# A change to a kernel

A Trainium2 kernel in raw Bass. Each change is traced through the code before it is run; then its result is given, and at the end why.

## The inputs

From the reference program:

~~~python
D_MODEL = 1024
BATCH = 1
SEQ = 256
DEPTH = 2
N_A = DEPTH // 2
N_B = DEPTH - N_A
POOL_WINDOWS = (2, 4, 8, 16)
POOL_GROUP = D_MODEL // len(POOL_WINDOWS)
N_HEADS = 16
HEAD_DIM = 64
N_KV_GROUPS = 4
HEADS_PER_GROUP = N_HEADS // N_KV_GROUPS
CMP_STRIDE = 16
CMP_LEN = 2 * CMP_STRIDE
CMP_HIDDEN = 128
SLC_BLOCK = 64
N_SELECT = 16
WINDOW = 512
Q_BLOCK = 64
N_BRANCH = 3
ROPE_THETA = 500000.0
ROT_DIM = HEAD_DIM // 4
D_FF = 2816
CONV_W = 3
PLE_DIM = 256
EPS = 1e-6
NEG = -1e30
FORCE_SCORE = 1e4
GRID_W = 64
CTX_LEN = 256
N_MOD = 6
SSD_HEADS = 16
SSD_HEAD_DIM = 64
SSD_INNER = SSD_HEADS * SSD_HEAD_DIM
SSD_GROUPS = 4
SSD_STATE = 128
SSD_CONV = 5
SSD_CHUNK = 128
SSD_BC = SSD_GROUPS * SSD_STATE
SSD_CONV_DIM = SSD_INNER + 2 * SSD_BC
SSD_STATE_COLS = SSD_CONV_DIM + 2 * SSD_HEADS
CF_CH = 1024
CF_KERNEL = 31
AB_IN = SSD_INNER + SSD_STATE_COLS + 2 * CF_CH
AB_OUT = SSD_INNER + CF_CH
HG_HEADS = 8
HG_DK = 128
HG_DV = D_MODEL // HG_HEADS
HG_KEY = HG_HEADS * HG_DK
def setup_inputs(seed=0):
    out = dict(first_inputs(seed))
    for name, value in second_inputs(seed + 1).items():
        if name != "x":
            out[name + "_2"] = value
    return out
def setup_inputs(seed=0):
    import zlib
    import numpy as np
    out = dict(_drawn_inputs(seed))
    spreads = {}
    factors = {'cmp_pos_k': 4.206,
     'cf_dw_b_2': 3.074,
     'cf_ln_b_2': 3.688,
     'hg_lb_2': 19.452,
     'norm_kv': 2.987,
     'ssd_conv_b_2': 3.086}
    for name, (base, spread) in spreads.items():
        noise = np.random.default_rng([zlib.crc32(name.encode()), seed]).standard_normal(out[name].shape)
        drawn = base * np.exp(spread * noise) if base else spread * noise
        out[name] = jnp.asarray(drawn.astype(out[name].dtype))
    for name, factor in factors.items():
        out[name] = (out[name] * factor).astype(out[name].dtype)
    return out
~~~

## The kernel

This version passes the check below. Parts that the changes do not touch are left out, as marked.

~~~python
from contextlib import ExitStack, contextmanager
import numpy as np
import concourse.bass as bass
from concourse import mybir
F32 = mybir.dt.float32
F32R = mybir.dt.float32r
BF16 = mybir.dt.bfloat16
I32 = mybir.dt.int32
U32 = mybir.dt.uint32
ALU = mybir.AluOpType
ACT = mybir.ActivationFunctionType
AX = mybir.AxisListType
P = 128
D = 1024
KD = D // P
T = 256
# ... lines 17 to 21 left out
WINDOWS = (2, 4, 8, 16)
# ... lines 23 to 30 left out
KF = DFF // P
# ... lines 32 to 38 left out
class Kit:
# ... lines 40 to 44 left out
        self.ps = ctx.enter_context(nc.psum_tensor("ps", [P, 8, 512], F32))
# ... lines 46 to 55 left out
    def refill(self, sp, first, count, used, per=1, mult=1, base=0):
        count = max(0, min(count, self.n_slots - RING - first))
        rounds = count // RING
        def one(s, i):
# ... lines 60 to 72 left out
        at = n % RING
# ... lines 74 to 87 left out
        mm = pe.matmul(k.ps[:, NORM_BANK, 0:n], k.ones[:, :], k.sq[:, t, 0:n], start=(t == 0), stop=(t == KD - 1))
# ... lines 89 to 121 left out
def pool_mixer(k, x, gain, scale, rcount_in):
    nc = k.nc
    first = k.take(2)
    with ExitStack() as local:
        hp = local.enter_context(nc.sbuf_tensor("pool_h", [P, KD, MAXWIN + T], F32))
        wa = local.enter_context(nc.sbuf_tensor("pool_wa", [P, KD, MAXWIN + T], F32))
        wb = local.enter_context(nc.sbuf_tensor("pool_wb", [P, KD, MAXWIN + T], F32))
        u = local.enter_context(nc.sbuf_tensor("pool_u", [P, KD, T], F32))
        rcount = local.enter_context(nc.sbuf_tensor("pool_rcount", [P, len(WINDOWS), T], F32))
        with stage_semaphores(nc, "pool", *NORM_SEMS, "loaded", "u_ready", "mixed") as sems, \
# ... lines 132 to 141 left out
            def _(dve):
# ... lines 143 to 147 left out
                src, gt = hp, KD // len(WINDOWS)
                for gi, w in enumerate(WINDOWS):
                    dst, t0 = (wa, wb)[gi % 2], gi * gt
# ... lines 151 to 156 left out
                    dve.tensor_tensor(u[:, t0:t0 + gt, :], u[:, t0:t0 + gt, :], hp[:, t0:t0 + gt, MAXWIN:],
                                      ALU.subtract).then_inc(u_ready, 1)
                    src = dst
# ... lines 160 to 164 left out
            def _(pe):
                norm_tensor(k, pe, norm, T)
                for s in range(2):
                    w = k.slot(pe, first + s)
                    for gg in range(2):
                        pe.wait_ge(u_ready, 2 * s + gg + 1)
# ... lines 171 to 181 left out
def conv_ffn(k, x, gain, taps, name):
# ... lines 183 to 187 left out
    WB = 4
# ... lines 189 to 191 left out
    with ExitStack() as local:
# ... lines 193 to 202 left out
        with stage_semaphores(nc, name, *NORM_SEMS, "x_rounded", "x_split", "rounded", "h_split", "used", "w_rounded", "w_split",
# ... lines 204 to 216 left out
                def matmul(out, u, t, xt, start, stop):
                    return product_of_parts(pe, out, (w_hi[:, u % WB, t, :], w_lo[:, u % WB, t, :]), xt, start, stop)
# ... lines 219 to 251 left out
            def _(act):
                def split(u):
                    if u < UNITS:
                        if u >= WB:
                            act.wait_ge(used, u - WB + 1)
                        act.copy(w_hi[:, u % WB], k.slot(act, first + u)).then_inc(w_rounded, 1)
# ... lines 258 to 274 left out
                for p in range(KF):
# ... lines 276 to 282 left out
                    for half in range(2):
                        ch = p + half * KF
                        act.activation(y[:, p % YB, half], product(p, half), ACT.Identity,
                                       scale=taps[:, ch:ch + 1, 2], bias=taps[:, ch:ch + 1, 3]).then_inc(based, 1)
# ... lines 287 to 296 left out
            def _(dve):
                def split(u):
                    if u < UNITS:
                        dve.wait_ge(w_rounded, u + 1)
                        dve.tensor_tensor(w_lo[:, u % WB], k.ring[:, (first + u) % RING], w_hi[:, u % WB], ALU.subtract
                                          ).then_inc(w_split, 1)
# ... lines 303 to 309 left out
                def split_h(t):
                    dve.wait_ge(rounded, t + 1)
                    dve.tensor_tensor(h_lo[:, t, :], k.h[:, t, 0:T], h_hi[:, t, :], ALU.subtract).then_inc(h_split, 1)
# ... lines 313 to 328 left out
                def scale(p):
                    dve.wait_ge(used, 2 * p + 2)
                    dve.tensor_tensor(v[:, p % YB, :, :], k.ps[:, p % BANKS, :].rearrange("p (h t) -> p h t", h=2),
                                      k.rstd[:, 0:T].unsqueeze(1).broadcast_to([P, 2, T]), ALU.mult).then_inc(scaled, 1)
                    dve.drain()
                scale(0)
                for p in range(KF):
# ... lines 336 to 338 left out
                    for back in (1, 2):
                        for half in range(2):
                            ch = p + half * KF
# ... lines 342 to 355 left out
                    dve.tensor_tensor(hid[:, 1, p], y[:, p % YB, 0], hid[:, 0, p], ALU.subtract).then_inc(hidden, 1)
# ... lines 357 to 362 left out
def ple(k, x, gain, p_in, name, context=None, scale=None):
    nc = k.nc
    KP = PLE // P
    WB, GB = 3, 3
    proj_slots, gate_slots = k.take(2), k.take(KD)
    order = [gate_slots + 1, gate_slots + 2, proj_slots, proj_slots + 1] + [gate_slots + m for m in range(3, KD)]
    own, other = slice(T, T2), slice(0, T)
    BEFORE = KD // 2 if context is not None else 1
    with ExitStack() as local:
# ... lines 372 to 379 left out
        with stage_semaphores(nc, name, "loaded", "p_rounded", "p_split", "x_scaled", "x_rounded", "x_split", "squared", "summed",
# ... lines 381 to 449 left out
            def _(act):
                def cast(i):
                    if i >= WB:
                        act.wait_ge(used, i - WB + 1)
                    act.copy(w_hi[:, i % WB], k.slot(act, order[i])).then_inc(w_rounded, 1)
# ... lines 455 to 512 left out
            def _(dve):
                def split(i):
                    dve.wait_ge(w_rounded, i + 1)
                    dve.tensor_tensor(w_lo[:, i % WB], k.ring[:, order[i] % RING], w_hi[:, i % WB], ALU.subtract).then_inc(w_split, 1)
                def apply_root(m):
                    if m:
                        dve.wait_ge(used, order.index(gate_slots + m) + 1)
# ... lines 520 to 533 left out
                for t in range(KD):
                    dve.wait_ge(x_rounded, t + 1)
                    dve.tensor_tensor(x_lo[:, t, :], k.h[:, t, own], x_hi[:, t, :], ALU.subtract).then_inc(x_split, 1)
# ... lines 537 to 542 left out
                dve.tensor_tensor(pt_lo[:, :, :], pt[:, :, :], pt_hi[:, :, :], ALU.subtract).then_inc(p_split, 1)
# ... lines 544 to 565 left out
def nsa(k, x, gain_kv, gain_q, pos, rope, gate_w_in, cmp_w1_in, cmp_small_in, masks_in, modulated):
# ... lines 567 to 573 left out
    with local:
# ... lines 575 to 578 left out
        with ExitStack() as tmp:
            def tb(name, shape, dtype=F32):
                return tmp.enter_context(nc.sbuf_tensor(name, shape, dtype))
# ... lines 582 to 614 left out
            CROSS, OUT, S1, S0, T0 = 0, 1, 2, 4, 6
            with stage_semaphores(nc, "nsa", "normed", "loaded", "w1_loaded", "cleared", "q_normed", "used", "angled", "sined",
# ... lines 617 to 659 left out
                def _(pe):
# ... lines 661 to 669 left out
                    def cross_keys(r):
# ... lines 671 to 673 left out
                        pe.matmul(k.ps[:, OUT, 0:T], turn, k_raw[:, r % 2, :], start=True, stop=True).then_inc(k_crossed, 1)
# ... lines 675 to 820 left out
                def _(act):
# ... lines 822 to 847 left out
                    def exps(m):
# ... lines 849 to 851 left out
                        act.activation(own, own, ACT.Exp).then_inc(c_expd, 1)
# ... lines 853 to 885 left out
                def _(dve):
# ... lines 887 to 975 left out
                    def weigh(m):
# ... lines 977 to 1002 left out
                        dve.tensor_tensor(own, own, total[:, :, :, 0].rearrange("p q h -> p h q").unsqueeze(3)
                                          .broadcast_to([P, 2, QT, NCMP]), ALU.mult).then_inc(weighted, 1)
                    def keep_out(m):
                        dve.wait_ge(mixed, m + 1)
                        dve.tensor_copy(attn[:, m, :], k.ps[:, OUT, 0:T]).then_inc(out_kept, 1)
# ... lines 1008 to 1098 left out
    at = {}
    def put(name, arr):
        at[name] = (sum(c.shape[1] for c in cl), arr.shape[1])
# ... lines 1102 to 1129 left out
    for row in (0, HD):
# ... lines 1131 to 1148 left out
TT = T2 // P
SH, SP_, SG, SN = 16, 64, 4, 128
SREP = SH // SG
XBC = (SH * SP_ + 2 * SG * SN) // P
# ... lines 1153 to 1156 left out
GH, GC = 8, 64
NCH = T // GC
EXPERTS, EGROUPS, EPG, TOPK = 16, 4, 4, 2
# ... lines 1160 to 1184 left out
        at = j * MOD_RUN
        if at % D == 0:
            of = w(at // D)
        mm = pe.matmul(k.ps[j * MOD_CG:(j + 1) * MOD_CG, bank, :], padded[:, t, :], of[:, at % D:at % D + MOD_RUN],
                       start=(t == 0), stop=(t == KD - 1))
# ... lines 1190 to 1192 left out
        mm = pe.transpose(k.ps[:, bank, q * P:(q + 1) * P], rows[:, q * P:(q + 1) * P], k.ident[:, :])
# ... lines 1194 to 1197 left out
        tiles = slice(third * 16 + q, (third + 1) * 16, 4)
        of = k.ps[:, bank, q * P:(q + 1) * P].rearrange("p (j r) -> p j r", r=MOD_CG)[:, :, 0:2]
# ... lines 1200 to 1231 left out
    of = ap[:, t, j * T:(j + 1) * T]
    return of.rearrange("p (w r) -> p r w", r=ROWS) if by_column and j else of
def token_order(k, t, j, by_column):
    of = k.h[:, t, j * T:(j + 1) * T]
# ... lines 1236 to 1274 left out
def even_in(k, x, col, first_gain, gain, shift, zs, xbc, dt, late_u, cond, padded, mod_bias, mods, weights, gains):
# ... lines 1276 to 1290 left out
    with ExitStack() as local:
        def sb(name, shape, dtype=F32):
            return local.enter_context(nc.sbuf_tensor(f"even_{name}", shape, dtype))
        WB = 3
# ... lines 1295 to 1300 left out
        with stage_semaphores(nc, "even_in", "first_normed", "made", "rounded", "h_split", "used", "w_rounded", "w_split",
# ... lines 1302 to 1379 left out
                def split(g):
                    if g < 2 * NM:
                        n, half = divmod(g, 2)
                        act.wait_ge(used, g + 1)
                        act.copy(w_hi[:, g % WB].rearrange("p a f -> p (a f)"),
                                 k.slot(act, at_slot[n])[:, half * HALF:(half + 1) * HALF, :].rearrange("p a f -> p (a f)")
                                 ).then_inc(w_rounded, 1)
# ... lines 1387 to 1458 left out
            def _(dve):
                def split(g):
                    if g < 2 * NM:
                        n, half = divmod(g, 2)
                        dve.wait_ge(w_rounded, g + 1)
                        dve.tensor_tensor(w_lo[:, g % WB], k.ring[:, at_slot[n] % RING, half * HALF:(half + 1) * HALF, :],
                                          w_hi[:, g % WB], ALU.subtract).then_inc(w_split, 1)
# ... lines 1466 to 1558 left out
def ssd(k, col, tri, dt, late_u, zs, xbc):
# ... lines 1560 to 1572 left out
        j, m, of = pooled[i], LATE_POOLED, late_u[:, LATE_POOLED - LATE_ALONE, :]
# ... lines 1574 to 1583 left out
    with ExitStack() as local:
# ... lines 1585 to 1593 left out
        to_end = sb("to_end", [P, TT, 2, SH])
# ... lines 1595 to 1609 left out
        with stage_semaphores(nc, "ssd", "a_ready", "la_ready", "cleared", "turned", "kept", "sums", "across", "rounded", "ended",
# ... lines 1611 to 1618 left out
            def _(pe):
# ... lines 1620 to 1648 left out
                def back(u):
# ... lines 1650 to 1654 left out
                    def places(h):
# ... lines 1656 to 1681 left out
                pe.matmul(k.ps[:, 7, 0:TT * 2 * SH], k.ones[:, :], la_flat, start=True, stop=True).then_inc(sums, 1)
# ... lines 1683 to 1699 left out
            def _(pool):
# ... lines 1701 to 1705 left out
                def weigh(i):
# ... lines 1707 to 1710 left out
                    pool.tensor_tensor(heads(xw[:, i % 2, :]), heads(xdt[:, i % 2, :]),
                                       to_end[:, c, d, :].unsqueeze(2).broadcast_to([P, SH, SP_]), ALU.mult).then_inc(xw_made, 1)
# ... lines 1713 to 1733 left out
            def _(act):
# ... lines 1735 to 1742 left out
                act.activation(aneg[:, :], col("a_log"), ACT.Exp).then_inc(a_ready, 1)
# ... lines 1744 to 1759 left out
                act.activation(cdec[:, :, :, :], cdec[:, :, :, :], ACT.Exp).then_inc(decayed, 1)
                for i in range(4, EARLY):
                    late_tap(i)
                for u, (s, d, c, g) in enumerate(units):
# ... lines 1764 to 1769 left out
                    if s:
                        ex = act.activation(ce[:, u % 2].rearrange("p h l -> p (h l)"), k.ps[:, 2 + u % 2, :], ACT.Exp)
# ... lines 1772 to 1776 left out
            def _(dve):
                pieces = [(j, part) for j in cf_order()[LATE_FROM:] for part in range(2)]
                def late_taps(count):
                    for j, part in pieces[:count]:
                        o, i = list(tap_parts(late_u[:, 0, :], cf[:, LATE_ALONE], j))[part]
# ... lines 1782 to 1785 left out
                def spread(i):
# ... lines 1787 to 1789 left out
                    dve.tensor_tensor(heads(xdt[:, i % 2, :]), heads(xs_tok[:, c, :]),
                                      dt4[:, c, d, :].unsqueeze(2).broadcast_to([P, SH, SP_]), ALU.mult).then_inc(xdt_made, 1)
                def front(u):
                    s, d, c, g = units[u]
                    dve.wait_ge(expd, u + 1)
                    if s:
                        dve.tensor_tensor(ce[:, u % 2], ce[:, u % 2], cf_[:, g, c * P:(c + 1) * P].unsqueeze(1).broadcast_to([P, SREP, P]),
                                          ALU.mult)
                    dve.tensor_tensor(seg[:, u % 2], seg[:, u % 2],
                                      k.ps[:, 4 + u % 2, 0:P].unsqueeze(1).broadcast_to([P, SREP, P]), ALU.mult).then_inc(mixed, 1)
# ... lines 1800 to 1830 left out
                dve.tensor_tensor(la[:, :, :, :].rearrange("p t d h -> p t (d h)"), dt[:, :, :],
                                  aneg[:, :].unsqueeze(1).broadcast_to([P, TT, 2 * SH]), ALU.mult).then_inc(la_ready, 1)
# ... lines 1833 to 1835 left out
                dve.tensor_scalar(never[:, :, :], tri[:, :, :], 1.0, -NEG, ALU.subtract, ALU.mult)
                late_taps(5)
                for d in range(2):
# ... lines 1839 to 1841 left out
                    lw = dve.tensor_tensor(ac_t[low, :, :].rearrange("p c l -> p (c l)"), k.ps[own, 5, :],
                                           ac_t[own, :, :].rearrange("p c l -> p (c l)"), ALU.subtract)
                lw.then_inc(rows_made, 1)
                dve.wait_ge(sums, 1)
                flat = [a[:, :, :, :].rearrange("p t d h -> p (t d h)") for a in (acum, to_end, nacum, cdec)]
# ... lines 1847 to 1850 left out
                dve.tensor_tensor(flat[1], flat[3], flat[0], ALU.subtract).then_inc(ended, 1)
# ... lines 1852 to 1870 left out
def even_out(k, x, col, zs, cf, gate, late):
# ... lines 1872 to 1875 left out
    HALF, WB, BANKS, NS = TILES // 2, 3, 4, 2 * KD
    Z_BANK, MEAN_BANK, C_BANK = 7, 6, 5
    with ExitStack() as local:
# ... lines 1879 to 1884 left out
        with stage_semaphores(nc, "even_out", "w_rounded", "w_split", "used", "z_squared", "z_rounded", "z_split", "z_summed",
# ... lines 1886 to 1933 left out
                def split(g):
                    if g < 2 * NS:
                        n, half = divmod(g, 2)
                        if g >= WB:
                            act.wait_ge(used, g - WB + 1)
                        act.copy(w_hi[:, g % WB].rearrange("p a f -> p (a f)"),
                                 k.slot(act, first + n)[:, half * HALF:(half + 1) * HALF, :].rearrange("p a f -> p (a f)")
                                 ).then_inc(w_rounded, 1)
# ... lines 1942 to 1970 left out
            def _(dve):
                def split(g):
                    if g < 2 * NS:
                        n, half = divmod(g, 2)
                        dve.wait_ge(w_rounded, g + 1)
                        dve.tensor_tensor(w_lo[:, g % WB], k.ring[:, (first + n) % RING, half * HALF:(half + 1) * HALF, :],
                                          w_hi[:, g % WB], ALU.subtract).then_inc(w_split, 1)
# ... lines 1978 to 1993 left out
                for t in range(KD):
                    dve.wait_ge(z_rounded, t + 1)
                    dve.scalar_tensor_tensor(zs_lo[:, t, :], zs[:, t, :], gain[:, t:t + 1], zs_hi[:, t, :],
                                             ALU.mult, ALU.subtract).then_inc(z_split, 1)
# ... lines 1998 to 2022 left out
                for t in range(KD):
                    dve.wait_ge(c_rounded, t + 1)
                    dve.tensor_tensor(cf_lo[:, t, :], cf[:, t, :], cf_hi[:, t, :], ALU.subtract).then_inc(c_split, 1)
# ... lines 2026 to 2051 left out
def moe_route(k, x, segs, gain, shift, router_w, router_b, name, n, tt_n, comb, place, chosen, late, most, rows, rows_hbm):
# ... lines 2053 to 2055 left out
    with ExitStack() as local:
# ... lines 2057 to 2063 left out
        with stage_semaphores(nc, f"{name}_route", *NORM_SEMS, "made", "ready", "routed", "scored", "picked", "placed",
# ... lines 2065 to 2109 left out
            def _(dve):
# ... lines 2111 to 2120 left out
                tt_(sel[:, :, :, :].rearrange("p t g e -> p t (g e)"), score[:, :, :, :].rearrange("p t g e -> p t (g e)"),
                    router_b.unsqueeze(1).broadcast_to([P, tt_n, EXPERTS]), ALU.add)
# ... lines 2123 to 2132 left out
                gs = wk[4].rearrange("p (t g) -> p t g", g=EGROUPS)
                isg = wk[5].rearrange("p (t g) -> p t g", g=EGROUPS)
                dve.tensor_reduce(top[:, 0, :], gs, AX.X, ALU.max)
                dve.drain()
                tt_(isg, gs, top[:, 0, :].unsqueeze(2).broadcast_to([P, tt_n, EGROUPS]), ALU.is_equal)
                dve.memset(top[:, 1, :], 1.0)
                dve.drain()
                for g in range(EGROUPS):
                    tt_(isg[:, :, g], isg[:, :, g], top[:, 1, :], ALU.mult)
                    tt_(top[:, 1, :], top[:, 1, :], isg[:, :, g], ALU.subtract)
# ... lines 2143 to 2154 left out
                tt_(c4, r4, wk[5].unsqueeze(2).broadcast_to([P, G, EPG]), ALU.mult)
# ... lines 2156 to 2161 left out
                tt_(comb[:, :, :], rank[:, :, :, :].rearrange("p t g e -> p t (g e)"),
                    top[:, 3, :].unsqueeze(2).broadcast_to([P, tt_n, EXPERTS]), ALU.mult)
# ... lines 2164 to 2172 left out
def moe_experts(k, name, tt_n, first, comb, place, chosen, pick, share, slot_number, tok_number, rows_hbm, y_hbm):
    nc = k.nc
    GU = KD
    with ExitStack() as local:
        def sb(nm, shape, dtype=F32):
            return local.enter_context(nc.sbuf_tensor(f"{name}_{nm}", shape, dtype))
        WB = 4
# ... lines 2180 to 2185 left out
        own = sb("own", [P, 2, KD, P], F32R)
# ... lines 2187 to 2193 left out
        with stage_semaphores(nc, f"{name}_experts", "tok_made", "selected", "idx_summed", "idx_made", "got_even", "got_odd",
# ... lines 2195 to 2213 left out
            def _(sp):
                count = EXPERTS if first + EXPERTS * RING + RING <= k.n_slots else EXPERTS - 1
                def one(s, e):
# ... lines 2217 to 2219 left out
                with sp.Fori(0, count) as e:
                    for s in range(RING):
                        one(s, e)
                if count < EXPERTS:
                    for s in range(k.n_slots - first - EXPERTS * RING):
                        one(s, EXPERTS - 1)
# ... lines 2226 to 2306 left out
                def split(e, *steps):
                    for j in steps:
                        act.wait_ge(used, step(e, j) + 1)
                        act.copy(w_hi[:, j % WB].rearrange("p h f -> p (h f)"),
                                 k.slot(act, first + GU + j, e).rearrange("p a f -> p (a f)")).then_inc(w_rounded, 1)
# ... lines 2312 to 2353 left out
            def _(dve):
# ... lines 2355 to 2361 left out
                def split(e, *steps):
                    for j in steps:
                        dve.wait_ge(w_rounded, step(e, j) + 1)
                        dve.tensor_tensor(w_lo[:, j % WB].rearrange("p h f -> p (h f)"),
                                          k.ring[:, (first + GU + j) % RING].rearrange("p a f -> p (a f)"),
                                          w_hi[:, j % WB].rearrange("p h f -> p (h f)"), ALU.subtract).then_inc(w_split, 1)
                def split_own(e, half):
                    dve.wait_ge(own_rounded, e * 2 + half + 1)
                    part = slice(half * 4, (half + 1) * 4)
                    dve.tensor_tensor(own[:, 1, part, :].rearrange("p a f -> p (a f)"), k.ps[:, TURN_IN + half, :],
                                      own[:, 0, part, :].rearrange("p a f -> p (a f)"), ALU.subtract).then_inc(own_split, 1)
# ... lines 2373 to 2375 left out
                def pick_rows():
                    ok, at, rest, mine = [wk[:, i] for i in range(4)]
                    far = float(2 * EXPERTS * P)
                    def over(ap):
                        return ap.unsqueeze(2).broadcast_to([P, tt_n, EXPERTS])
                    dve.scalar_tensor_tensor(ok, place[:, :, :], P - 0.5, chosen[:, :, :], ALU.is_lt, ALU.mult)
                    dve.scalar_tensor_tensor(at, slot_number[:, 0:EXPERTS].unsqueeze(1).broadcast_to([P, tt_n, EXPERTS]), float(P),
# ... lines 2383 to 2388 left out
                    dve.scalar_tensor_tensor(rest, ok, far, at, ALU.mult, ALU.subtract)
# ... lines 2390 to 2399 left out
                    dve.tensor_tensor(mine, mine, at, ALU.subtract)
                    dve.drain()
                    dve.tensor_reduce(share[:, 1, :], mine, AX.X, ALU.add)
                def turn(e, s, i, looped=False):
# ... lines 2404 to 2407 left out
                    if down:
# ... lines 2409 to 2411 left out
                        dve.tensor_tensor(hid_t[:, 1].rearrange("p a f -> p (a f)"), k.ps[:, TURN_HID, :],
                                          hid_t[:, 0].rearrange("p a f -> p (a f)"), ALU.subtract).then_inc(hid_split, 1)
# ... lines 2414 to 2447 left out
def moe_combine(k, x, segs, gate, name, tt_n, pick, share, rows, y_hbm):
# ... lines 2449 to 2451 left out
    with stage_semaphores(nc, f"{name}_combine", "scaled", "mixed", "turned", *[f"got{t}" for t in range(tt_n)]) as sems, \
# ... lines 2453 to 2455 left out
        def _(pool):
            for tt in range(tt_n):
                for c, to in enumerate((rows, other)):
# ... lines 2459 to 2476 left out
        def _(dve):
            for j, s in enumerate(segs):
# ... lines 2479 to 2487 left out
def moe_late(k, x, segs, gate, name, n, tt_n, first, late, fullest):
    nc = k.nc
    with ExitStack() as local:
# ... lines 2491 to 2496 left out
        with stage_semaphores(nc, name, "read", "spread", "diag_made", "product", "gated", "hidden", "down", "added"
# ... lines 2498 to 2547 left out
            def _(dve):
                with dve.If(fullest > P):
                    dve.sem_inc(hidden, PRE)
                    dve.sem_inc(added, PRE)
                    with dve.Fori(0, EXPERTS) as ex:
# ... lines 2553 to 2562 left out
                        for m in range(KD):
                            dve.wait_ge(down, ex * KD + m + 1 + KD)
                            for j, s in enumerate(segs):
# ... lines 2566 to 2569 left out
def odd_mixer(k, x, col, gain, shift, gate, hmask, reset):
# ... lines 2571 to 2573 left out
    with outer:
# ... lines 2575 to 2580 left out
        with ExitStack() as local:
            def tb(name, shape, dtype=F32):
                return local.enter_context(nc.sbuf_tensor(name, shape, dtype))
# ... lines 2584 to 2587 left out
            ke = spare[:, 0:2, :]
            kx = spare[:, 2:6, :].rearrange("p (s d) t -> p s d t", s=2)
            ket = spare[:, 6:8, :].rearrange("p d (a k) -> p d a k", a=TT)
            gs = (k.root, k.rstd)
            h_hi = tb("hg_h_hi", [P, KD, T2], F32R)
            h_lo = tb("hg_h_lo", [P, KD, T2], F32R)
            w_hi = tb("hg_w_hi", [P, WB, TILES, P], F32R)
            w_lo = tb("hg_w_lo", [P, WB, TILES, P], F32R)
            lb = tb("hg_lbs", [P, 3, GH])
            logs = tb("hg_logs", [P, 2, T2])
# ... lines 2598 to 2606 stand in the diff
            FACTOR = (2, 2, 3, 3, 4, 4, 5, 5)
            o_hi, o_lo = h_hi[:, :, 0:T], h_lo[:, :, 0:T]
            QB, QM, KM, KB = range(4)
            HC = GC // 2
            PR, TURN, ATT, STATE, OUT = (0, 1, 2), 3, 4, (5, 6), 7
            with stage_semaphores(nc, "odd", *NORM_SEMS, "made", "rounded", "h_split", "used", "w_rounded", "w_split",
                                  "lb1", "lb2", "lb3", "v_made", "v_kept", "taken", "logged", "kx_made", "cum", "expd", "rels",
                                  "turned", "turn_kept", "atts", "att_kept", "states", "chained", "mixed", "kept",
                                  "unit_made", "o_squared", "o_summed", "o_rooted", "o_inverted", "o_spread", "o_normed", "o_rounded", "o_split") as sems, \
                    nc.Block(name="odd", no_gpsimd_drain=True) as block:
                norm, (made, rounded, h_split, used, w_rounded, w_split, lb1, lb2, lb3, v_made, v_kept, taken, logged, kx_made,
                       cum, expd, rels, turned, turn_kept, atts, att_kept, states, chained, mixed, kept,
# ... lines 2619 to 2621 left out
                        return [[F0 + 3 * h + i] for i in range(3)]
                    at = G0 + 4 * (h - GH)
                    return [[at, at + 1], [at + 2], [at + 3]] if at < O0 else [[], [], []]
                ROUNDS = GH + 3
# ... lines 2626 to 2634 stand in the diff
                @block.gpsimd
                def _(pool):
                    pool.memset(unit[:, :], 0.0)
                    pool.drain()
                    pool.memset(unit[:, GH - 1:GH], 1.0).then_inc(unit_made, 1)
                @block.tensor
                def _(pe):
# ... lines 2642 to 2667 left out
                    def turn_ends(h, d):
# ... lines 2669 to 2674 left out
                        for a in range(TT):
                            mm = pe.transpose(k.ps[:, TURN, a * P:(a + 1) * P], ke[:, d, a * P:(a + 1) * P], k.ident[:, :])
                        mm.then_inc(turned, 1)
                    def attend(h, d):
# ... lines 2679 to 2681 left out
                        for j, (q_at, k_at) in enumerate(((QM, KM), (QB, KB))):
                            for a in range(2):
                                mm = pe.matmul(k.ps[:, ATT, (2 * j + a) * P:(2 * j + a + 1) * P],
                                               rel[:, d, k_at, a * P:(a + 1) * P], rel[:, d, q_at, a * P:(a + 1) * P],
                                               start=True, stop=True)
                        mm.then_inc(atts, 1)
# ... lines 2688 to 2698 stand in the diff
                        pe.wait_ge(att_kept, 2 * h + 2)
                        pe.wait_ge(chained, 2 * h + 2)
                        if h:
                            pe.wait_ge(kept, h)
                        for d in range(2):
# ... lines 2704 to 2712 stand in the diff
                    def sum_squares(part, first, last):
                        pe.wait_ge(o_squared, part + 1)
                        n = last - first
                        for h in range(first, last):
                            r = h - first
                            mm = pe.matmul(k.ps[0:n, OUT, T:T2], unit[:, GH - 1 - r:GH - 1 - r + n], osq[:, h, :],
                                           start=(r == 0), stop=(r == n - 1))
                        mm.then_inc(o_summed, 1)
                    def spread(h, first, last, part):
# ... lines 2722 to 2724 left out
                        pe.matmul(k.ps[:, FACTOR[h], at:at + T], k.ident[0:n, h - first:h - first + 1].broadcast_to([n, P]),
                                  logs[0:n, part, 0:T], start=True, stop=True).then_inc(o_spread, 1)
# ... lines 2727 to 2734 left out
                    for h in range(ROUNDS):
                        places = tiles(h)
# ... lines 2737 to 2743 left out
                        for n in places[0]:
# ... lines 2745 to 2748 left out
                        for n in places[1]:
# ... lines 2750 to 2757 left out
                        for n in places[2]:
# ... lines 2759 to 2774 left out
                def _(act):
                    def split(n):
                        if n < NS:
                            act.wait_ge(used, n + 1)
                            act.copy(w_hi[:, n % WB], k.slot(act, in_slots + n)).then_inc(w_rounded, 1)
# ... lines 2780 to 2785 left out
                    act.activation(lb[:, 0:2, :], lb[:, 0:2, :], ACT.Exp).then_inc(lb2, 1)
# ... lines 2787 to 2796 left out
                    def keep_turned(h, d):
                        act.wait_ge(turned, 2 * h + d + 1)
                        act.activation(ket[:, d].rearrange("p a k -> p (a k)"), k.ps[:, TURN, :], ACT.Copy).then_inc(turn_kept, 1)
                    def exps(h, d):
                        u = 2 * h + d
# ... lines 2802 to 2810 stand in the diff
                        act.wait_ge(o_summed, part + 1)
                        act.activation(logs[0:n, part, 0:T], k.ps[0:n, OUT, T:T2], ACT.Sqrt, scale=1.0 / P, bias=k.eps[0:n, 0:1]
                                       ).then_inc(o_rooted, 1)
# ... lines 2814 to 2826 left out
                    def logs_of(h):
                        act.drain()
                        for d in range(2):
                            if h:
                                act.wait_ge(cum, 2 * h + d - 1)
                            act.activation(logs[:, d, :], kx[:, h % 2, d, :], ACT.Ln, scale=lb[:, 1, h:h + 1], bias=lb[:, 0, h:h + 1]
# ... lines 2833 to 2837 left out
                    for h in range(ROUNDS):
                        places = tiles(h)
                        if live(h - 3):
                            act.wait_ge(mixed, h - 2)
                            if h - 3 == GH - 1:
                                act.activation(osq[:, h - 3, :], k.ps[:, OUT, 0:T], ACT.Square).then_inc(o_squared, 1)
                            act.activation(o[:, h - 3, :], k.ps[:, OUT, 0:T], ACT.Copy).then_inc(kept, 1)
# ... lines 2845 to 2851 left out
                        for n in places[0]:
# ... lines 2853 to 2857 left out
                        for n in places[0]:
                            take(n)
                        for n in places[1]:
# ... lines 2861 to 2864 left out
                        for n in places[2]:
# ... lines 2866 to 2882 left out
                def _(dve):
                    def split(n):
                        if n < NS:
                            dve.wait_ge(w_rounded, n + 1)
                            dve.tensor_tensor(w_lo[:, n % WB], k.ring[:, (in_slots + n) % RING], w_hi[:, n % WB], ALU.subtract
                                              ).then_inc(w_split, 1)
                    dve.tensor_tensor(lb[:, 2, :], lb_in[:, 0:GH], lb_in[:, GH:], ALU.max)
                    dve.drain()
                    for i in range(2):
                        lw = dve.tensor_tensor(lb[:, i, :], lb_in[:, i * GH:(i + 1) * GH], lb[:, 2, :], ALU.subtract)
                    lw.then_inc(lb1, 1)
                    for n in range(WB):
# ... lines 2895 to 2901 stand in the diff
                    dve.reciprocal(lb[:, 2, :], lb[:, 2, :])
                    dve.drain()
                    dve.tensor_tensor(lb[:, 0, :], lb[:, 1, :], lb[:, 2, :], ALU.mult)
                    dve.drain()
                    dve.tensor_scalar(lb[:, 1, :], lb[:, 0, :], -1.0, 1.0, ALU.mult, ALU.add)
                    dve.drain()
                    dve.tensor_scalar(lb[:, 2, :], lb[:, 1, :], -1.0, None, ALU.mult).then_inc(lb3, 1)
                    for n in range(F0):
# ... lines 2910 to 2936 stand in the diff
                        dve.tensor_scalar(rin[:, d, 2, :], rin[:, d, 0, :], 0.0, None, ALU.max)
                        dve.tensor_scalar(rin[:, d, 0, :], rin[:, d, 0, :], 0.0, None, ALU.min).then_inc(cum, 1)
                    def weigh(h, d):
                        u = 2 * h + d
# ... lines 2941 to 2944 left out
                        dve.tensor_tensor(ke[:, d, :], ke[:, d, :], kk, ALU.mult)
                        dve.tensor_tensor(rel[:, d, QB:QM + 1, :], rel[:, d, QB:QM + 1, :], qh.unsqueeze(1).broadcast_to([P, 2, T]), ALU.mult)
                        dve.tensor_tensor(rel[:, d, KM:KB + 1, :], rel[:, d, KM:KB + 1, :],
                                          kk[:, T:].unsqueeze(1).broadcast_to([P, 2, T]), ALU.mult)
                        dve.tensor_tensor(qs[:, h % 2, d, :], qs[:, h % 2, d, :], qh, ALU.mult).then_inc(rels, 1)
                    def mask(h, d):
                        dve.wait_ge(atts, 2 * h + d + 1)
                        for j in range(2):
                            if j:
                                dve.drain()
                            cp = dve.copy_predicated(
                                att[:, d], hmask[:, 2 * j + d, :].bitcast(I32).unsqueeze(1).broadcast_to([P, 2, P]),
                                k.ps[:, ATT, 2 * j * P:2 * (j + 1) * P].rearrange("p (a l) -> p a l", a=2))
# ... lines 2958 to 2973 stand in the diff
                        dve.reciprocal(logs[0:n, part, 0:T], logs[0:n, part, 0:T]).then_inc(o_inverted, 1)
                    def gate_out(first, last):
                        dve.wait_ge(taken, G0 - F0 + last)
                        dve.wait_ge(o_squared, 1 + first // LATE)
# ... lines 2978 to 2984 left out
                    def split_out(t):
                        dve.wait_ge(o_rounded, t + 1)
                        dve.tensor_tensor(o_lo[:, t, :], o[:, t, :], o_hi[:, t, :], ALU.subtract).then_inc(o_split, 1)
                    for h in range(ROUNDS):
                        places = tiles(h)
# ... lines 2990 to 2993 left out
                            mask(h - 2, 0)
                            chain(h - 2, 0)
                        for n in places[0]:
# ... lines 2997 to 3007 stand in the diff
                            gate_out(0, LATE)
                            invert(0, LATE)
                        for n in places[2]:
# ... lines 3011 to 3033 left out
def second_block_stream(a):
# ... lines 3035 to 3039 left out
    tiles = out_tiles(np.concatenate([w[:, :dt0], w[:, cf0:]], axis=1))
    v0, g0 = 8 + XBC, 8 + XBC + 8
    order = [i for m in range(8) for i in (v0 + m, g0 + m)] + list(range(8 + XBC))
    late = KD
    for step, i in enumerate(order):
# ... lines 3045 to 3066 left out
def second_block_cols(a, cl, at):
    def put(name, arr):
        at[name] = (sum(c.shape[1] for c in cl), arr.shape[1])
        cl.append(arr)
    def spread(row):
        return np.broadcast_to(np.asarray(row).reshape(1, -1), (P, np.asarray(row).size))
# ... lines 3073 to 3093 left out
def second_block_shape_constants():
    i = np.arange(P)
    tri0 = (i[:, None] <= i[None]).astype(np.float32)
    half = i // (GC // 2)
    near = half[:, None] == half[None]
    same = (i[:, None] // GC == i[None] // GC) & ~near
    reset = (np.arange(T2) % GC != 0).astype(np.float32)
    number = (i[:, None, None] + P * np.arange(TT)[None, :, None] + np.zeros((1, 1, 2))).astype(np.float32).reshape(P, 2 * TT)
    return np.concatenate([tri0, tri0.T, tri0 * near, tri0.T * near, tri0 * same, tri0.T * same, np.broadcast_to(reset, (P, T2)),
                           np.broadcast_to(i.astype(np.float32), (P, P)), number], 1)
def second_block(k, x, col, tri, hmask, reset, slot_number, tok_number, modulated, late, stop=None):
# ... lines 3105 to 3123 left out
    odd_mixer(k, x, col, gains[:, 1, 0], part(1, 0), part(1, 2), hmask, reset)
# ... lines 3125 to 3127 left out
def build_program(nc, ins, out, n_slots, col_at):
    with ExitStack() as ctx:
        k = Kit(nc, ctx, ins["weights"], n_slots)
        stored = ctx.enter_context(nc.semaphore("stored"))
        both = k.sb("both", [P, KD, T2])
# ... lines 3133 to 3138 left out
        reset = masks[:, 6 * P:6 * P + T2]
# ... lines 3140 to 3158 left out
        second_block(k, both, col, tri, hmask, reset, slot_number, tok_number, modulated, (masks[:, 2 * P:6 * P + T2], ins["masks"][:, 2 * P:6 * P + T2]))
# ... lines 3160 to 3166 left out
    first, parts, at = first_block_arrays(a)
# ... lines 3168 to 3182 left out
    arrays, at = lay_out({n: np.asarray(v) for n, v in inputs.items()})
# ... lines 3184 to 3191 left out
~~~

## The check

Each version is built for the chip and then run in the instruction-level simulator with its race detector on. The run must end, and the outputs must be finite and agree with the reference within bounds. A version can fail by a data race, a semaphore race, a deadlock, NaN or inf, wrong values, a read of memory that it has not written, or a refusal by the build. The simulator fills memory that was never written with NaN and refuses most reads of bytes that still belong to an earlier tile.

## Change 1, to the kernel above

~~~diff
--- before.py
+++ after.py
@@ -2598,9 +2598,9 @@
             qs = tb("hg_qs", [P, 2, 2, T])
             rin = tb("hg_rin", [P, 2, 3, T])
             rel = tb("hg_rel", [P, 2, 4, T])
-            dec = tb("hg_dec", [P, 2, 2, 2 * NCH])
+            dec = tb("hg_dec", [P, 2, 2, NCH])
             att = tb("hg_att", [P, 2, 2, P])
-            sin = tb("hg_s_in", [P, 2, NCH + 1, P])
+            sin = tb("hg_s_in", [P, 2, NCH, P])
             unit = tb("hg_unit", [P, 2 * GH - 1])
             osq = kx.rearrange("p s d t -> p (s d t)").rearrange("p (h t) -> p h t", h=GH)
             LATE = GH - 2
@@ -2626,9 +2626,10 @@
                 def live(h):
                     return 0 <= h < GH
                 def order(d):
-                    ctx_ch = list(range(NCH))
-                    lat_ch = list(range(NCH, 2 * NCH))
-                    return (ctx_ch + lat_ch) if d == 0 else (ctx_ch[::-1] + lat_ch[::-1])
+                    return range(NCH) if d == 0 else range(NCH - 1, -1, -1)
+                def chunk_ends(d):
+                    at = GC - 1 if d == 0 else 0
+                    return logs[:, d, T:].rearrange("p (c t) -> p c t", t=GC)[:, :, at]
                 @block.sync
                 def _(sp):
                     k.refill(sp, in_slots, NS, w_split)
@@ -2688,11 +2689,13 @@
                     def carry(h, d):
                         u = 2 * h + d
                         pe.wait_ge(turn_kept, u + 1)
-                        if u:
-                            pe.wait_ge(chained, u)
-                        for c in order(d)[:-1]:
-                            a, r = c // 2, c % 2 * GC
-                            mm = pe.matmul(k.ps[:, STATE[c % 2], a * P:(a + 1) * P], ket[r:r + GC, d, a, :],
+                        if h:
+                            pe.wait_ge(chained, u - 1)
+                        for a in range(2):
+                            pe.matmul(k.ps[:, STATE[d], 0:P], ket[:, d, a, :], v[:, a, h * P:(h + 1) * P], start=(a == 0), stop=(a == 1))
+                        for i, c in enumerate(order(d)[:-1]):
+                            a, r = 2 + c // 2, c % 2 * GC
+                            mm = pe.matmul(k.ps[:, STATE[d], (i + 1) * P:(i + 2) * P], ket[r:r + GC, d, a, :],
                                            v[r:r + GC, a, h * P:(h + 1) * P], start=True, stop=True)
                         mm.then_inc(states, 1)
                     def mix(h):
@@ -2704,9 +2707,8 @@
                             for a in range(2):
                                 pe.matmul(k.ps[:, OUT, a * P:(a + 1) * P], v[:, 2 + a, h * P:(h + 1) * P], att[:, d, a, :],
                                           start=(d == 0 and a == 0), stop=False, skip_group_check=True)
-                            for i, c in enumerate(order(d)[NCH:]):
-                                cc = c - NCH
-                                mm = pe.matmul(k.ps[:, OUT, cc * GC:(cc + 1) * GC], sin[:, d, 1 + i, :],
+                            for i, cc in enumerate(order(d)):
+                                mm = pe.matmul(k.ps[:, OUT, cc * GC:(cc + 1) * GC], sin[:, d, i, :],
                                                qs[:, h % 2, d, cc * GC:(cc + 1) * GC], start=False, stop=(d == 1 and i == NCH - 1),
                                                skip_group_check=True)
                         mm.then_inc(mixed, 1)
@@ -2802,9 +2804,9 @@
                         act.wait_ge(cum, u + 1)
                         if h:
                             act.wait_ge(atts, u - 1)
-                        act.activation(ke[:, d, :], logs[:, d, :], ACT.Exp)
-                        act.activation(dec[:, h % 2, d, :], dec[:, h % 2, d, :], ACT.Exp)
-                        act.activation(qs[:, h % 2, d, :], gs[d][:, T:], ACT.Exp)
+                        act.activation(ke[:, d, :], gs[d][:, :], ACT.Exp)
+                        act.activation(dec[:, h % 2, d, :], chunk_ends(d), ACT.Exp)
+                        act.activation(qs[:, h % 2, d, :], logs[:, d, T:], ACT.Exp)
                         act.activation(rel[:, d, QB:QM + 1, :], rin[:, d, 0:2, :], ACT.Exp)
                         act.activation(rel[:, d, KM:KB + 1, :], rin[:, d, 1:3, :], ACT.Exp, scale=-1.0).then_inc(expd, 1)
                     def root(part, n):
@@ -2895,7 +2897,8 @@
                         split(n)
                     mod_norm_split(k, dve, norm, x, gain, shift, made, rounded, h_hi, h_lo, h_split, by_column=True)
                     dve.memset(att[:, :, :, :], 0.0)
-                    dve.memset(sin[:, :, :, :], 0.0)
+                    dve.memset(gs[0][:, T - 1:T], 0.0)
+                    dve.memset(gs[1][:, 0:1], 0.0)
                     dve.wait_ge(lb2, 1)
                     dve.tensor_tensor(lb[:, 2, :], lb[:, 0, :], lb[:, 1, :], ALU.add)
                     dve.drain()
@@ -2910,27 +2913,25 @@
                         split(n + WB)
                     def decays(h, d):
                         u = 2 * h + d
-                        gg, L, own_dec = gs[d], logs[:, d, :], dec[:, h % 2, d, :]
+                        raw, to_end = logs[:, d, :], gs[d]
+                        sums = raw[:, T:]
                         dve.wait_ge(logged, u + 1)
                         if h:
                             dve.wait_ge(expd, u - 1)
-                        dve.tensor_tensor_scan(gg[:, :], reset, L, 0.0, ALU.mult, ALU.add)
-                        dve.drain()
-                        chunks = gg[:, :].rearrange("p (c t) -> p c t", t=GC)
-                        dve.tensor_copy(own_dec, chunks[:, :, GC - 1])
-                        dve.drain()
-                        end = own_dec.unsqueeze(2).broadcast_to([P, 2 * NCH, GC])
+                        one = reset[:, 1:2].broadcast_to([P, T - 1])
                         if d == 0:
-                            dve.tensor_tensor(L.rearrange("p (c t) -> p c t", t=GC), end, chunks, ALU.subtract)
+                            dve.tensor_tensor_scan(sums, reset[:, T:], sums, 0.0, ALU.mult, ALU.add)
+                            dve.tensor_tensor_scan(to_end[:, 0:T - 1][:, ::-1], one, raw[:, 1:T][:, ::-1], 0.0, ALU.mult, ALU.add)
                             mid, edge = HC // 2 - 1, HC - 1
                         else:
-                            dve.tensor_tensor(L, gg[:, :], L, ALU.subtract)
-                            dve.drain()
-                            dve.tensor_tensor(chunks, end, L.rearrange("p (c t) -> p c t", t=GC), ALU.subtract)
-                            dve.drain()
+                            dve.tensor_tensor_scan(sums[:, ::-1], reset[:, T:], sums[:, ::-1], 0.0, ALU.mult, ALU.add)
+                            dve.tensor_tensor_scan(to_end[:, 1:T], one, raw[:, 0:T - 1], 0.0, ALU.mult, ALU.add)
                             mid, edge = HC // 2, HC
+                        dve.drain()
+                        dve.tensor_tensor(to_end[:, T:].rearrange("p (c t) -> p c t", t=GC), chunk_ends(d).unsqueeze(2).broadcast_to([P, NCH, GC]),
+                                          sums.rearrange("p (c t) -> p c t", t=GC), ALU.subtract)
                         for i, size, ref in ((0, GC, edge), (1, HC, mid)):
-                            own = gg[:, T:].rearrange("p (c t) -> p c t", t=size)
+                            own = sums.rearrange("p (c t) -> p c t", t=size)
                             refs = own[:, :, ref:ref + 1].broadcast_to([P, T // size, size])
                             dve.tensor_tensor(rin[:, d, i, :].rearrange("p (c t) -> p c t", t=size), own, refs, ALU.subtract)
                         dve.drain()
@@ -2958,16 +2959,11 @@
                         cp.then_inc(att_kept, 1)
                     def chain(h, d):
                         dve.wait_ge(states, 2 * h + d + 1)
+                        dve.tensor_copy(sin[:, d, 0, :], k.ps[:, STATE[d], 0:P])
                         for i, c in enumerate(order(d)[:-1]):
-                            if i:
-                                dve.drain()
-                            src = sin[:, d, 0, :] if i < NCH else sin[:, d, 1 + i - NCH, :]
-                            dst = sin[:, d, 0, :] if i < NCH - 1 else sin[:, d, 1 + i + 1 - NCH, :]
-                            own = k.ps[:, STATE[c % 2], c // 2 * P:(c // 2 + 1) * P]
-                            if i == 0:
-                                ch = dve.tensor_copy(dst, own)
-                            else:
-                                ch = dve.scalar_tensor_tensor(dst, src, dec[:, h % 2, d, c:c + 1], own, ALU.mult, ALU.add)
+                            dve.drain()
+                            ch = dve.scalar_tensor_tensor(sin[:, d, i + 1, :], sin[:, d, i, :], dec[:, h % 2, d, c:c + 1],
+                                                          k.ps[:, STATE[d], (i + 1) * P:(i + 2) * P], ALU.mult, ALU.add)
                         ch.then_inc(chained, 1)
                     def invert(part, n):
                         dve.wait_ge(o_rooted, part + 1)
@@ -2997,11 +2993,11 @@
                             split(n + WB)
                         if live(h - 1):
                             weigh(h - 1, 0)
-                        for n in places[1]:
-                            split(n + WB)
                         if live(h - 2):
                             mask(h - 2, 1)
                             chain(h - 2, 1)
+                        for n in places[1]:
+                            split(n + WB)
                         if live(h - 1):
                             weigh(h - 1, 1)
                         if h == GH + 1:
~~~

### Trace

1. The hunks in order.
 - `dec` shrinks to NCH columns and `sin` to NCH slots.
 - `order(d)` now covers latent chunks only. `chunk_ends` is a new view of `logs`.
 - `carry` waits on `chained` at u-1, puts direction d in bank `STATE[d]`, and sums the context in two matmuls.
 - `mix` reads `sin[:, d, i]`.
 - `exps` swaps its sources: `ke` from `gs`, `dec` from `chunk_ends`, `qs` from `logs`.
 - Two one-column memsets of `gs` are added, and the `sin` memset goes.
 - `decays` scans in place in `logs` and writes `gs`.
 - `chain` starts with a copy and does three updates.
 - `mask`/`chain` of (h-2, 1) move ahead of the `places[1]` splits.

2. Sizes: T=256, GC=64, NCH=4, T2=512. `dec` goes from 8 to 4 columns and `sin` from 5 to 4 slots, so SBUF use falls. `reset[:, 1:2]` is 1 because 1 % 64 is not 0. Its broadcast [P, 255] matches `raw[:, 1:T]` and `raw[:, 0:T-1]`.

3. Do the scans give the right decays?
 - For d=0, the reversed output starts at column 254 with raw[255], then column 253 with raw[254]+raw[255]. Column 0 ends with raw[1..255]. This is the log decay after each token up to the context end, and column 255 should be 0.
 - For d=1, column 1 gets raw[0] and column 255 gets raw[0..254]. Column 0 should be 0. The context runs backwards there, so its end is token 0.
 - For latent d=0, the sum is an inclusive prefix per chunk.
 - For latent d=1, reversed steps 0, 64, 128 and 192 reset at tokens 255, 191, 127 and 63, the chunk tops.
 - `chunk_ends` takes column 63 for d=0 and column 0 for d=1, which is the full chunk sum each time. End minus `sums` equals the old `L`, and `sums` equals the old `gg`. The arithmetic agrees.

4. Who writes the missing columns? `dve.memset(gs[0][:, T - 1:T], 0.0)` and `dve.memset(gs[1][:, 0:1], 0.0)` do. The scans write 0:255 and 1:256 and the subtraction writes T:, so neither column is touched again in the printed lines. ACT reads all 512 columns after `cum`, which is later in the DVE queue with drains between. The memsets follow `mod_norm_split` on DVE. Its body is left out, but its `made`/`rounded`/`h_split` arguments show DVE making h and then waiting for the rounding.

5. Is the in-place scan safe? `sums` is both an input and the output with identical order, so each element is read before its own write. The second scan reads 0:T of `logs` only, disjoint from T:. A drain comes before `chunk_ends` and `rin` read `sums`. The `rin` instructions do not read `to_end`, and the next drain precedes the max/min. Both scan inputs are SBUF tensors spanning all 128 partitions, so their start quadrants agree.

6. WAR on `logs` and `gs`. `decays(h, d)` waits for expd >= u-1, that is, exps of u-2, the previous head in the same direction. At h=1, d=0 this is u=2, expd >= 1. ACT's `logs_of` waits for cum >= 2h+d-1, and every DVE read of `logs` in `decays` comes before that increment. ACT's `exps` already read `logs` before the change, for `ke`, and the `act.drain()` that opens `logs_of` still puts the overwrite behind these reads.

7. The first write of `dec` moves from DVE to ACT. The slot h%2 was read by `chain(h-2, d)`. The old `decays(h, d)` wrote the same slot from the DVE queue, so that chain precedes it there, and the move only puts the chain of d=1 earlier. ACT writes after `cum` >= u+1, hence after that read. For the later read, chain waits for `states`, which needs `turn_kept`, `turned` and the weighted `ke` behind `expd`, and `expd` stands on the last activation of the group. Ordered.

8. State numbers.
 - For d=0, order[:-1] is 0, 1, 2, so a is 2, 2, 3 and r is 0, 64, 0. The slots are columns 128, 256 and 384, ending at 512, inside one bank. Slot 0 holds the context from a=0, 1.
 - `v[:, 2 + a]` in `mix` confirms that latent rows start at a=2.
 - `chain` writes sin 0, then 1, 2 and 3 with dec[0], dec[1] and dec[2]. `mix` pairs chunk order[i] with sin[i].
 - For d=1, chunks 3, 2, 1 feed slots 1..3. All four slots are written before `mixed`, so the removed memset is not missed.

9. Bank reuse. `carry(h, d)` waits for chained >= u-1, which is chain(h-1, d). For u=3 that is chained >= 2, chain(0,1) being index 1. Bank 5 holds only d=0 and bank 6 only d=1, so a DVE read of the other direction is on another bank. The first head needs no wait. The later `start=True` clears only has_written bits after the context group has stopped, so no partial sum is lost.

10. Do row tiles conflict? The old code used `STATE[c % 2]`, so r=0 and r=64 went to different banks. Now c=0 (rows 0..63) and c=1 (rows 64..127) are adjacent and write the same bank at columns 128 and 256. The Trainium skill's PSUM page says that different row tiles writing one bank at the same time raise a collision on the chip. Its TensorE page says that matmuls start and complete in program order, yet row tiles can overlap. The columns are disjoint and both writers sit on one queue. The skill does not say whether a simulator reports this overlap. It remains the open risk.

11. `sin` reuse against PE. Mask (h, d) runs just before chain and must already be behind mix(h-1), since `att[:, d]` is single-buffered for the same `mix`. Slot 0 now shares that guard. `mix` waits for chained >= 2h+2 before reading.

12. Does the move deadlock? In round h the DVE now waits for states(h-2, 1) before splitting `places[1]` units plus WB. PE's units of this round were split WB units earlier, and splits through `places[0]` plus WB are already issued. PE's exact order and WB are left out, but a lead of three units covers rounds of three, and in rounds of four the lead starts from at+1. `carry` no longer waits for the chain of the other direction, which loosens the cycle. No closed cycle shows.

13. Weighing. Values, initialisation, space and cross-engine order all close. The riskiest access is the adjacent half-height matmuls into `k.ps[:, STATE[d], ...]`. Their disjoint columns and in-order completion on one queue close it for instruction-level results, though not for the hardware rule, so a bank conflict report is the main alternative. The forecast is a narrow pass.

Verdict before the run: it passes the check (chance of passing: 60 in 100).

### Result

The version failed with a data race.

~~~text
PsumBankConflict: PSUM bank conflict (core 0): PE WRITE(ps) and the earlier PE WRITE(ps) both use PSUM bank 5, partitions 0-31, and nothing orders them: the earlier instruction is PE instruction #8387 and engine PE is only synchronized with PE instructions through #8356. PSUM collision: two Tensor Engine matmuls from different row tiles (stationary operands at SBUF partitions 0 and 64, tiling mode 64x128) write the same PSUM bank quadrant (partitions 0-127 and 0-127) without ordering. The PE array runs different row tiles of one tiling mode concurrently; on trn2 this is NRT error 1004 (PSUM_COLLISION) at 4 or more fp32 columns per matmul and silently wrong sums at 1-2 columns.
Prior Instruction I-18205 :  PE Matmult out=[dt.float32@ps_set+2688:[[4096, 128], [1, 128]]] in=[dt.float32@sq_set+2048:[[4096, 64], [1, 128]], dt.float32@h_set+3328:[[4096, 64], [1, 128]]] start_tensor_calc=True stop_tensor_calc=True tile_size=(64, 128) tile_position=(0, 0) 
Current Instruction I-18206 :  PE Matmult out=[dt.float32@ps_set+2816:[[4096, 128], [1, 128]]] in=[dt.float32@sq_set+264192:[[4096, 64], [1, 128]], dt.float32@h_set+265472:[[4096, 64], [1, 128]]] start_tensor_calc=True stop_tensor_calc=True tile_size=(64, 128) tile_position=(64, 0) 
~~~

## Trying a fix

Step 10 found it: I-18205 and I-18206 are `carry`'s c=0 and c=1, rows 0 and 64, both in `STATE[d]`, bank 5. Each row tile needs its own bank again. Both directions then share the banks, so `carry` must again wait for chained >= u.

~~~diff
--- before.py
+++ after.py
@@ -2690,11 +2690,11 @@
                         u = 2 * h + d
                         pe.wait_ge(turn_kept, u + 1)
-                        if h:
-                            pe.wait_ge(chained, u - 1)
+                        if u:
+                            pe.wait_ge(chained, u)
                         for a in range(2):
-                            pe.matmul(k.ps[:, STATE[d], 0:P], ket[:, d, a, :], v[:, a, h * P:(h + 1) * P], start=(a == 0), stop=(a == 1))
-                        for i, c in enumerate(order(d)[:-1]):
+                            pe.matmul(k.ps[:, STATE[0], 0:P], ket[:, d, a, :], v[:, a, h * P:(h + 1) * P], start=(a == 0), stop=(a == 1))
+                        for c in order(d)[:-1]:
                             a, r = 2 + c // 2, c % 2 * GC
-                            mm = pe.matmul(k.ps[:, STATE[d], (i + 1) * P:(i + 2) * P], ket[r:r + GC, d, a, :],
+                            mm = pe.matmul(k.ps[:, STATE[c % 2], (a - 1) * P:a * P], ket[r:r + GC, d, a, :],
                                            v[r:r + GC, a, h * P:(h + 1) * P], start=True, stop=True)
                         mm.then_inc(states, 1)
@@ -2960,9 +2960,9 @@
                     def chain(h, d):
                         dve.wait_ge(states, 2 * h + d + 1)
-                        dve.tensor_copy(sin[:, d, 0, :], k.ps[:, STATE[d], 0:P])
+                        dve.tensor_copy(sin[:, d, 0, :], k.ps[:, STATE[0], 0:P])
                         for i, c in enumerate(order(d)[:-1]):
                             dve.drain()
                             ch = dve.scalar_tensor_tensor(sin[:, d, i + 1, :], sin[:, d, i, :], dec[:, h % 2, d, c:c + 1],
-                                                          k.ps[:, STATE[d], (i + 1) * P:(i + 2) * P], ALU.mult, ALU.add)
+                                                          k.ps[:, STATE[c % 2], (1 + c // 2) * P:(2 + c // 2) * P], ALU.mult, ALU.add)
                         ch.then_inc(chained, 1)
                     def invert(part, n):
~~~

Bank 5 receives the context and the row-0 tiles, bank 6 only the row-64 tiles, at columns 128 to 383, and `chain` reads the same places. The wait for chained >= u keeps PE off banks that DVE still reads. That wait stood in the passing kernel, and `chain(h, 0)` has not moved, so it should close no cycle. The moved `chain(h-2, 1)` and the full-height context matmuls remain untested risks; a pass is likelier. Chance of passing: 77 in 100.

The patched version passed the check.

The run bears out the fault and the patch cures it: the row tiles are in separate banks (the patched version was not run on a chip). "Each row tile needs its own bank again" is too strong: a semaphore wait between `carry`'s row tiles would also order them and keep `STATE[d]`. Given up are the bank per direction and the looser `chained` wait; the moved `chain` was not tested alone. The try's claim that the wait closes no cycle rests on PE's round order, which stands in left-out lines; only the passing run supports it.

## Why change 1 failed

The Trainium skill's PSUM page decides it: different row tiles may not write one bank × quadrant at the same time, and disjoint columns do not help. Before the change `STATE[c % 2]` chose the bank by the same parity that chose the rows, so adjacent half-height matmuls never met in one bank.

A chip would be harmed: the skill page reports error 1004 at 4 or more fp32 columns, and each matmul here writes 128. This kernel was not run on a chip.

The trace in hindsight. Step 10 found the pair and cited the collision. It then set against the rule that "The columns are disjoint and both writers sit on one queue", and step 13 closed it through "in-order completion". Completion order does not stop row tiles from running at the same time: the Trainium skill's TensorE page shows them starting about 4 ns apart. The printed loop has no wait between the two matmuls, so the fault was certain from the code. Whether a simulator reports it was the wrong question to leave open.

Step 12 is also unsound: it says WB is left out, then relies on "a lead of three units". The moved `chain` stands in the patched version, which passed, so no deadlock arose in that run. Steps 3, 8 and 9 hold on values, slots and `chained` counts.

To carry over. When matmuls whose operands cover only some of the row groups, such as half-height ones at partitions 0 and 64, get new PSUM destinations, list row tile and bank for each pair with no wait between them. Writes from two different row tiles of one tiling mode into one bank × quadrant are a fault unless a wait or an explicit drain orders them, whatever columns they use.
